# Modulated layer with mLSTM heads, causal pooling and gated convolutional feed-forward

A Trainium2 kernel in Tile, and a series of changes to it. Each change is traced through the code, then its result is given.

The kernel takes 2048 prompt tokens and 64 sample tokens through one layer in four groups of 512 tokens, the last of which also carries the sample tokens. Each weight block of `stream` is fetched into `raw` and split into `wh` and `wl`, and `gemm` multiplies high and low parts in three passes into PSUM tiles of tag `mm`, or `m2` in the down projection. Much of the remaining work is written as generators (`lstm`, `poolmix`, `norm1`, `ada`, `bcast` and others) that wait in the queues `bg` and are advanced by `tick`, `drain` and `gemm` between matmuls, so the order in which the code writes and reads a tile is decided by tick counts. The eight `hl` tags have two slots each and hold in turn the normed input, the mixer outputs `mix` and the feed-forward activations. Tile places the semaphores and reuses slots, and the second half reads `x2d` back from DRAM for the feed-forward part.

## The inputs

The reference program's inputs, by name, type and shape:

~~~text
x_prompt: float32 [1, 2048, 1024]
x_sample: float32 [1, 64, 1024]
state_pool: float32 [1, 1, 15, 512]
state_mlstm_C: float32 [1, 1, 4, 128, 128]
state_mlstm_n: float32 [1, 1, 4, 128]
state_mlstm_m: float32 [1, 1, 4]
state_conv: float32 [1, 1, 2, 5632]
c_prompt: float32 [1, 1024]
c_sample: float32 [1, 1024]
w_ada: float32 [1, 1024, 6144]
b_ada: float32 [1, 6144]
g_norm1: float32 [1, 1024]
w_in: float32 [1, 1024, 2568]
b_gate: float32 [1, 8]
w_pool: float32 [1, 4, 128, 128]
s_pool: float32 [1, 512]
g_head: float32 [1, 512]
w_out: float32 [1, 1024, 1024]
g_norm2: float32 [1, 1024]
w_up: float32 [1, 1024, 5632]
w_conv: float32 [1, 3, 5632]
b_conv: float32 [1, 5632]
w_down: float32 [1, 2816, 1024]
g_final: float32 [1024]
~~~

## The kernel

This version passes the check below.

~~~python
from contextlib import ExitStack
import numpy as np
import concourse.bass as bass
import concourse.tile as tile
from concourse import mybir
from concourse._compat import with_exitstack
F32 = mybir.dt.float32
F32R = mybir.dt.float32r
AF = mybir.ActivationFunctionType
ALU = mybir.AluOpType
PSUM = bass.MemoryType.PSUM
DRAM = bass.MemoryType.DRAM
P = 128
D = 1024
KD = D // P
TP, TS = 2048, 64
NTOK = TP + TS
GT = 512
NG = TP // GT
TMAX = GT + TS
NF = 22
PARTS = ((0, 8), (8, 16), (16, 22))
EPS = 1e-6
HD = 128
NH = 4
VC = (256, 264)
WN = 4 * 264
NEG = -1.0e30
V_G1, V_G2, V_GF, V_SP, V_GH = 0, 8, 16, 24, 28
V_BC, V_WC, V_BA, V_CP, V_SC = 32, 76, 208, 256, 272
NV = 360
C_ID, C_L127, C_L63, C_CNT = 0, 128, 256, 384
NCST = 448
@with_exitstack
def tile_layer(ctx: ExitStack, tc: tile.TileContext, xT, vecs, cst, rst, rowv, w_ada, w_qkou, w_v, w_pool,
               w_out, w_up, w_down, st_C, st_pool, yT, o_pool, o_C, o_m, o_conv):
    nc = tc.nc
    act, dve, pool, pe = nc.scalar, nc.vector, nc.gpsimd, nc.tensor
    cp = ctx.enter_context(tc.tile_pool(name="cp", bufs=1))
    wp = ctx.enter_context(tc.tile_pool(name="wp", bufs=3))
    hl = ctx.enter_context(tc.tile_pool(name="hl", bufs=2))
    sp = ctx.enter_context(tc.tile_pool(name="sp", bufs=7))
    sm = ctx.enter_context(tc.tile_pool(name="sm", bufs=2))
    pm = ctx.enter_context(tc.tile_pool(name="pm", bufs=4, space=PSUM))
    p2 = ctx.enter_context(tc.tile_pool(name="p2", bufs=4, space=PSUM))
    dr = ctx.enter_context(tc.tile_pool(name="dr", bufs=1, space=DRAM))
    def mm_ps():
        return pm.tile([P, 512], F32, tag="mm", name="mm")
    def m2_ps():
        return p2.tile([P, 512], F32, tag="m2", name="m2")
    def scr():
        return sp.tile([P, TMAX], F32, tag="scr", name="scr")
    bg = ([], [], [], [])
    def tick(i=0):
        q = bg[i]
        while q:
            try:
                next(q[0])
                return
            except StopIteration:
                q.pop(0)
    def drain(*which):
        for i in which or (0, 1, 2, 3):
            while bg[i]:
                tick(i)
    V = cp.tile([P, NV], F32, tag="V", name="V")
    nc.sync.dma_start(out=V, in_=vecs)
    C = cp.tile([P, NCST], F32, tag="C", name="C")
    nc.sync.dma_start(out=C, in_=cst[:, :NCST])
    RST = cp.tile([4, TMAX], F32, tag="RST", name="RST")
    nc.sync.dma_start(out=RST, in_=rst)
    RV = cp.tile([4, 3], F32, tag="RV", name="RV")
    nc.sync.dma_start(out=RV, in_=rowv)
    ident = C[:, C_ID:C_ID + P]
    ones = cp.tile([P, P], F32, tag="ones", name="ones")
    pool.memset(ones, 1.0)
    half = cp.tile([P, 8], F32, tag="half", name="half")
    pool.memset(half, -0.5)
    ones_r = cp.tile([P, P], F32R, tag="ones_r", name="ones_r")
    dve.tensor_copy(ones_r, ones)
    ident_r = cp.tile([P, P], F32R, tag="ident_r", name="ident_r")
    dve.tensor_copy(ident_r, ident)
    MOD = cp.tile([P, 6, KD, 2], F32, tag="MOD", name="MOD")
    G1 = cp.tile([P, KD, 2], F32, tag="G1", name="G1")
    G2 = cp.tile([P, KD, 2], F32, tag="G2", name="G2")
    GH = cp.tile([P, NH], F32, tag="GH", name="GH")
    dve.tensor_scalar(out=GH, in0=V[:, V_GH:V_GH + NH], scalar1=0.5, scalar2=None, op0=ALU.mult)
    CA = cp.tile([P, KD, 2], F32, tag="CA", name="CA")
    act.activation(CA.rearrange("p k s -> p s k"),
                   V[:, V_CP:V_CP + 16].rearrange("p (s k) -> p s k", s=2), AF.Silu)
    MR = cp.tile([P, 256], F32, tag="MR", name="MR")
    pool.memset(MR, 0.0)
    def modcol(m):
        return lambda k, s: MOD[:, m, k, s:s + 1]
    sh1, gt1, sh2, gt2 = modcol(0), modcol(2), modcol(3), modcol(5)
    def ada(m, bufs=None):
        ps = mm_ps()
        for k in range(KD):
            if bufs is None:
                raw = wp.tile([P, WN], F32, tag="raw", name="raw")
                nc.sync.dma_start(out=raw[:, :1024], in_=w_ada[m, k])
            else:
                raw = bufs[k]
            for j in range(4):
                pe.matmul(ps[32 * j:32 * j + 2, :256], CA[:, k, :], raw[:, j * 256:(j + 1) * 256],
                          start=(k == 0), stop=(k == KD - 1))
            yield
        for j in range(4):
            if j % 2 == 0:
                act.activation(MR[32 * j:32 * j + 2, :], ps[32 * j:32 * j + 2, :256], AF.Copy)
            else:
                dve.tensor_copy(MR[32 * j:32 * j + 2, :], ps[32 * j:32 * j + 2, :256])
        yield
        pt = m2_ps()
        for n in range(2):
            pe.transpose(pt[:, n * P:(n + 1) * P], MR[:, n * P:(n + 1) * P], ident)
        dst = MOD[:, m].rearrange("p (j n) s -> p j n s", n=2)
        bia = V[:, V_BA + m * 8:V_BA + (m + 1) * 8].rearrange("p (j n) -> p j n", n=2)
        for n in range(2):
            src = pt[:, n * P:(n + 1) * P].rearrange("p (j t) -> p j t", t=32)
            dve.tensor_tensor(out=dst[:, :, n, :], in0=src[:, :, 0:2],
                              in1=bia[:, :, n].unsqueeze(2).broadcast_to([P, 4, 2]), op=ALU.add)
        if m in (1, 4):
            Gt, v0 = (G1, V_G1) if m == 1 else (G2, V_G2)
            dve.scalar_tensor_tensor(out=Gt, in0=MOD[:, m], scalar=1.0,
                                     in1=V[:, v0:v0 + 8].unsqueeze(2).broadcast_to([P, KD, 2]),
                                     op0=ALU.add, op1=ALU.mult)
        yield
    class Grp:
        pass
    groups = []
    for g in range(NG):
        o = Grp()
        o.g, o.t0 = g, g * GT
        o.last = g == NG - 1
        o.T = TMAX if o.last else GT
        o.blks = [(0, 288), (288, 576)] if o.last else [(0, GT)]
        o.segs = [(0, GT, 0)] + ([(GT, TMAX, 1)] if o.last else [])
        o.chunks = [(c * P, P, 0) for c in range(4)] + ([(GT, TS, 1)] if o.last else [])
        o.tsegs = [(0, 4, P, 0)] + ([(4, 5, TS, 1)] if o.last else [])
        o.pieces = []
        for bi, (lo, hi) in enumerate(o.blks):
            for (a, b, s) in o.segs:
                l, h = max(lo, a), min(hi, b)
                if l < h:
                    o.pieces.append((bi, l - lo, h - lo, l, h, s))
        groups.append(o)
    U_ORDER = (3, 2, 1, 0)
    stream = []
    for g in range(NG):
        stream += [(w_v[hv][kh], 4 * VC[hv]) for hv in range(2) for kh in range(2)]
        stream += [(w_qkou[b + hd], 1024) for hd in range(NH) for b in (4, 8, 12)]
        stream += [(w_qkou[gi], 1024) for gi in U_ORDER]
        stream += [(w_out[n], 1024) for n in range(KD)]
    for g in range(NG):
        for (f0, f1_) in PARTS:
            for f in range(f0, f1_):
                stream += [(w_up[f], 1024), (w_up[NF + f], 1024)]
            stream += [(w_down[n, :, f0 * P:f1_ * P], (f1_ - f0) * P) for n in range(KD)]
    ready = []
    pos = [0]
    def fetch():
        if pos[0] < len(stream):
            src, n = stream[pos[0]]
            pos[0] += 1
            raw = wp.tile([P, WN], F32, tag="raw", name="raw")
            nc.sync.dma_start(out=raw[:, :n], in_=src)
            wh = wp.tile([P, WN], F32R, tag="wh", name="wh")
            act.activation(wh[:, :n], raw[:, :n], AF.Copy)
            wl = wp.tile([P, WN], F32R, tag="wl", name="wl")
            dve.tensor_tensor(out=wl[:, :n], in0=raw[:, :n], in1=wh[:, :n].bitcast(F32), op=ALU.subtract)
            ready.append((wh, wl))
    def get_w():
        while len(ready) < 2:
            n = len(ready)
            fetch()
            if len(ready) == n:
                break
        return ready.pop(0)
    PASSES = ((0, 0), (0, 1), (1, 0))
    def gemm(ps, W, mv, o, ks=None, first=True, last=True, order=None, late=None):
        order = order or list(range(len(mv)))
        ks = ks or order
        for k in ks:
            if late is not None and k == late:
                drain(0, 2)
            for pi, (a, b) in enumerate(PASSES):
                for bi, (lo, hi) in enumerate(o.blks):
                    pe.matmul(ps[bi][:, :hi - lo], W[a][:, k * P:(k + 1) * P], mv[k][:, b, lo:hi],
                              start=(k == order[0] and pi == 0), stop=(k == order[-1] and pi == 2))
            if order.index(k) in (1, 2, 4, 6, 7):
                tick(0)
        for i in (1, 3):
            tick(i)
        for gen in list(bg[2]):
            if next(gen, 0) == 0:
                bg[2].remove(gen)
    def hl_tile(k):
        return hl.tile([P, 2, TMAX], F32R, tag=f"hl{k}", name=f"hl{k}")
    def split(dst, src, w):
        act.activation(dst[:, 0, :w], src, AF.Copy)
        dve.tensor_tensor(out=dst[:, 1, :w], in0=src, in1=dst[:, 0, :w].bitcast(F32), op=ALU.subtract)
    def sq_acc(ssum, src, T, first):
        if first:
            act.activation(ssum[:, :T], src, AF.Square)
        else:
            s = scr()
            act.activation(s[:, :T], src, AF.Square)
            pool.tensor_tensor(out=ssum[:, :T], in0=ssum[:, :T], in1=s[:, :T], op=ALU.add)
    def ssum_tile():
        return sp.tile([P, TMAX], F32, tag="ssum", name="ssum", bufs=1)
    def rstd_cols(ssum, o, out):
        ps = m2_ps()
        for ti, (lo, n, s) in enumerate(o.chunks):
            pe.matmul(ps[:n, ti:ti + 1], ssum[:, lo:lo + n], ones[:, 0:1], start=True, stop=True)
        for (a, b, n, s) in o.tsegs:
            dve.tensor_scalar(out=out[:n, a:b], in0=ps[:n, a:b], scalar1=1.0 / D, scalar2=EPS,
                              op0=ALU.mult, op1=ALU.add)
            pool.tensor_tensor(out=out[:n, a:b], in0=out[:n, a:b], in1=half[:n, :b - a], op=ALU.pow)
    def bcast(rs, o, box):
        rb = sp.tile([P, TMAX], F32, tag="rb", name="rb", bufs=1)
        dg = scr()
        dh = sp.tile([P, TMAX], F32R, tag="scr", name="dh")
        dl = sp.tile([P, TMAX], F32R, tag="scr", name="dl")
        for (a, b, n, s) in o.tsegs:
            lo = a * P
            w = (b - a) * n
            v = dg[:n, lo:lo + w].rearrange("p (t c) -> p t c", c=n)
            dve.tensor_tensor(out=v, in0=ident[:n, :n].unsqueeze(1).broadcast_to([n, b - a, n]),
                              in1=rs[:n, a:b].unsqueeze(2).broadcast_to([n, b - a, n]), op=ALU.mult)
            act.activation(dh[:n, lo:lo + w], dg[:n, lo:lo + w], AF.Copy)
            dve.tensor_tensor(out=dl[:n, lo:lo + w], in0=dg[:n, lo:lo + w], in1=dh[:n, lo:lo + w].bitcast(F32),
                              op=ALU.subtract)
        yield
        yield
        for (a, b, n, s) in o.tsegs:
            lo = a * P
            w = (b - a) * n
            ps = m2_ps()
            pe.matmul(ps[:, :w], ones_r[:n, :], dh[:n, lo:lo + w], start=True, stop=False)
            pe.matmul(ps[:, :w], ones_r[:n, :], dl[:n, lo:lo + w], start=False, stop=True)
            act.activation(rb[:, lo:lo + w], ps[:, :w], AF.Copy)
        box.append(rb)
        yield
    def modulate(dst, x, k, rb, G, sh, o):
        t = scr()
        for (a, b, s) in o.segs:
            dve.scalar_tensor_tensor(out=t[:, a:b], in0=x[:, a:b], scalar=G[:, k, s:s + 1], in1=rb[:, a:b],
                                     op0=ALU.mult, op1=ALU.mult)
            act.activation(dst[:, 0, a:b], t[:, a:b], AF.Identity, bias=sh(k, s))
            dve.scalar_tensor_tensor(out=dst[:, 1, a:b], in0=t[:, a:b], scalar=sh(k, s),
                                     in1=dst[:, 0, a:b].bitcast(F32), op0=ALU.add, op1=ALU.subtract)
    x2d = dr.tile([KD, P, NTOK], F32, tag="x2d", name="x2d")
    RS2 = cp.tile([P, NG, 5], F32, tag="RS2", name="RS2")
    with ExitStack() as actx:
        a1 = actx.enter_context(tc.tile_pool(name="a1", bufs=1))
        a2 = actx.enter_context(tc.tile_pool(name="a2", bufs=2))
        def load_x(k, o):
            x = scr()
            nc.sync.dma_start(out=x[:, :o.T], in_=xT[k, :, o.t0:o.t0 + o.T])
            return x
        def norm1(o, box):
            ssum = ssum_tile()
            for k in range(KD):
                x = load_x(k, o)
                sq_acc(ssum, x[:, :o.T], o.T, k == 0)
                if k % 4 == 3:
                    yield
            yield
            rs = sm.tile([P, 5], F32, tag="rs", name="rs")
            rstd_cols(ssum, o, rs)
            yield
            yield
            yield from bcast(rs, o, box)
        def norm1_apply(o, box, h):
            for k in range(KD):
                x = load_x(k, o)
                d = hl_tile(k)
                modulate(d, x, k, box[0], G1, sh1, o)
                h.append(d)
                yield
        def big(k):
            return hl_tile(k).bitcast(F32).rearrange("p a t -> p (a t)")
        o0 = groups[0]
        x0, c1, c0 = [], [], []
        for k in range(KD):
            x0.append(big(k))
            nc.sync.dma_start(out=x0[k][:, :GT], in_=xT[k, :, 0:GT])
        for k in range(KD):
            c1.append(big(k))
            nc.sync.dma_start(out=c1[k][:, :1024], in_=w_ada[1, k])
        ssum = ssum_tile()
        for k in range(KD):
            sq_acc(ssum, x0[k][:, :GT], GT, k == 0)
        rs = sm.tile([P, 5], F32, tag="rs", name="rs")
        rstd_cols(ssum, o0, rs)
        for _ in ada(1, c1):
            pass
        for k in range(KD):
            c0.append(big(k))
            nc.sync.dma_start(out=c0[k][:, :1024], in_=w_ada[0, k])
        box, h = [], []
        for _ in bcast(rs, o0, box):
            pass
        for k in range(KD):
            dve.tensor_tensor(out=x0[k][:, :GT], in0=x0[k][:, :GT], in1=box[0][:, :GT], op=ALU.mult)
        for _ in ada(0, c0):
            pass
        for k in range(KD):
            d = hl_tile(k)
            act.activation(d[:, 0, :GT], x0[k][:, :GT], AF.Identity, scale=G1[:, k, 0:1], bias=sh1(k, 0))
            dve.tensor_scalar(out=x0[k][:, :GT], in0=x0[k][:, :GT], scalar1=G1[:, k, 0:1], scalar2=sh1(k, 0),
                              op0=ALU.mult, op1=ALU.add)
            dve.tensor_tensor(out=d[:, 1, :GT], in0=x0[k][:, :GT], in1=d[:, 0, :GT].bitcast(F32), op=ALU.subtract)
            h.append(d)
        WPO = a1.tile([P, 4, P], F32, tag="WPO", name="WPO")
        nc.sync.dma_start(out=WPO, in_=w_pool)
        mask_r = a1.tile([P, 512], F32R, tag="mask_r", name="mask_r")
        E_r = a1.tile([36, NH, P], F32R, tag="E_r", name="E_r")
        for (dst, c0, np_) in ((mask_r, 0, P), (E_r.rearrange("p h n -> p (h n)"), 512, 36)):
            t = scr()
            nc.sync.dma_start(out=t[:np_, :512], in_=cst[:np_, NCST + c0:NCST + c0 + 512])
            dve.tensor_copy(dst, t[:np_, :512])
        R4 = a1.tile([P, TMAX], F32, tag="R4", name="R4")
        pool.memset(R4, 0.0)
        RHL = a1.tile([36, TMAX], F32R, tag="RHL", name="RHL")
        pool.memset(RHL.bitcast(F32), 0.0)
        M = a1.tile([4, TMAX + 2], F32, tag="M", name="M")
        pool.memset(M[:, 0:1], 0.0)
        dve.tensor_copy(M[:, GT + 1:GT + 2], RV[:, 2:3])
        CS = a1.tile([P, 2, NH, 129], F32, tag="CS", name="CS")
        pool.memset(CS[:, 0], 0.0)
        nc.sync.dma_start(out=CS[:, 1], in_=st_C)
        UH = a1.tile([P, 2, 4, 16], F32, tag="UH", name="UH")
        pool.memset(UH[:, 0], 0.0)
        nc.sync.dma_start(out=UH[:, 1], in_=st_pool)
        PO = a1.tile([P, 2, 4, 15], F32, tag="PO", name="PO")
        def proj_v(o, h):
            nt = len(o.chunks)
            va = a1.tile([P, 5, NH, 129], F32, tag="va", name="va")
            pool.memset(va[:, :, :, 128:129], 1.0)
            gt = sm.tile([P, 5, 8], F32, tag="gt", name="gt")
            for hv in range(2):
                cols = VC[hv]
                ps = [mm_ps() if ti < 4 else m2_ps() for ti in range(nt)]
                for kh in range(2):
                    W = get_w()
                    for ti, (lo, n, s) in enumerate(o.chunks):
                        for k4 in range(4):
                            for pi, (a, b) in enumerate(PASSES):
                                pe.matmul(ps[ti][:n, :cols], h[4 * kh + k4][:, b, lo:lo + n],
                                          W[a][:, k4 * cols:(k4 + 1) * cols],
                                          start=(kh == 0 and k4 == 0 and pi == 0),
                                          stop=(kh == 1 and k4 == 3 and pi == 2))
                        tick(0)
                    tick(1)
                for ti, (lo, n, s) in enumerate(o.chunks):
                    if hv == 1:
                        dve.tensor_copy(gt[:n, ti, :], ps[ti][:n, 256:264])
                    act.activation(va[:n, ti, 2 * hv:2 * hv + 2, 0:128],
                                   ps[ti][:n, :256].rearrange("p (h v) -> p h v", v=128), AF.Copy)
            return va, gt
        def gate_rows(o, gt, cols):
            T = o.T
            ir, z = scr(), scr()
            for (a, b, n, s) in o.tsegs:
                pi_, pf_ = m2_ps(), m2_ps()
                for ti in range(a, b):
                    c0 = (ti - a) * n
                    pe.transpose(pi_[:4, c0:c0 + n], gt[:n, ti, 0:4], ident[:n, :n])
                    pe.transpose(pf_[:4, c0:c0 + n], gt[:n, ti, 4:8], ident[:n, :n])
                w = (b - a) * n
                act.activation(ir[:4, a * P:a * P + w], pi_[:4, :w], AF.Identity, bias=RV[:, 0:1])
                dve.tensor_scalar(out=z[:4, a * P:a * P + w], in0=pf_[:4, :w], scalar1=RV[:, 1:2], scalar2=None,
                                  op0=ALU.add)
            e = scr()
            dve.scalar_tensor_tensor(out=e[:4, :T], in0=z[:4, :T], scalar=-1.0, in1=z[:4, :T],
                                     op0=ALU.mult, op1=ALU.max)
            act.activation(e[:4, :T], e[:4, :T], AF.Exp, scale=-1.0)
            act.activation(e[:4, :T], e[:4, :T], AF.Ln, bias=1.0)
            lf = z
            dve.scalar_tensor_tensor(out=lf[:4, :T], in0=z[:4, :T], scalar=0.0, in1=e[:4, :T],
                                     op0=ALU.min, op1=ALU.subtract)
            b_ = scr()
            dve.tensor_tensor_scan(out=b_[:4, :T], data0=RST[:, :T], data1=lf[:4, :T], initial=0.0,
                                   op0=ALU.mult, op1=ALU.add)
            mo = [1, GT + 2]
            for (a, b, s) in o.segs:
                w = b - a
                m0 = mo[s]
                if s == 0 and o.g > 0:
                    dve.tensor_copy(M[:, 0:1], M[:, GT:GT + 1])
                dve.tensor_tensor_scan(out=M[:, m0:m0 + w], data0=lf[:4, a:b], data1=ir[:4, a:b],
                                       initial=M[:, m0 - 1:m0], op0=ALU.add, op1=ALU.max)
            cc = e
            dve.tensor_tensor(out=cc[:4, :T], in0=ir[:4, :T], in1=b_[:4, :T], op=ALU.subtract)
            act.activation(R4[0:4, :T], cc[:4, :T], AF.Copy)
            r = ir
            for (a, b, n, s) in o.tsegs:
                lo, w, m0 = a * P, (b - a) * n, mo[s]
                dve.tensor_tensor(out=r[:4, lo:lo + w], in0=b_[:4, lo:lo + w], in1=M[:, m0:m0 + w], op=ALU.subtract)
                act.activation(R4[64:68, lo:lo + w], M[:, m0:m0 + w], AF.Copy, scale=-1.0)
                def v3(ap):
                    return ap.rearrange("p (t c) -> p t c", c=n)
                mp = v3(M[:, m0 - 1:m0 - 1 + w])[:, :, 0:1].broadcast_to([4, b - a, n])
                dve.tensor_tensor(out=v3(R4[32:36, lo:lo + w]), in0=v3(r[:4, lo:lo + w]), in1=mp, op=ALU.add)
                rl = v3(r[:4, lo:lo + w])[:, :, n - 1:n].broadcast_to([4, b - a, n])
                dve.tensor_tensor(out=v3(R4[96:100, lo:lo + w]), in0=v3(cc[:4, lo:lo + w]), in1=rl, op=ALU.add)
            act.activation(RHL[0:4, :T], r[:4, :T], AF.Copy)
            dve.tensor_tensor(out=RHL[32:36, :T], in0=r[:4, :T], in1=RHL[0:4, :T].bitcast(F32), op=ALU.subtract)
            for _ in range(7):
                yield
            CL = sm.tile([P, 5, 4, 4], F32, tag="CL", name="CL")
            GL = sm.tile([P, 20], F32, tag="GL", name="GL")
            for (a, b, n, s) in o.tsegs:
                pt = m2_ps()
                for ti in range(a, b):
                    pe.transpose(pt[:n, (ti - a) * P:(ti - a + 1) * P], R4[:, ti * P:ti * P + n], ident)
                for qn in range(4):
                    src = pt[:n, :(b - a) * P].rearrange("p (t c) -> p t c", c=P)[:, :, 32 * qn:32 * qn + 4]
                    if qn == 0:
                        dve.tensor_copy(CL[:n, a:b, qn, :], src)
                    else:
                        act.activation(CL[:n, a:b, qn, :], src, AF.Exp)
            yield
            yield
            pb = m2_ps()
            for (a, b, n, s) in o.tsegs:
                sel = C[:n, (C_L127 if s == 0 else C_L63):][:, :P]
                pe.matmul(pb[:, 4 * a:4 * b], sel, CL[:n, a:b, 1, :], start=True, stop=True)
            dve.tensor_copy(GL[:, :4 * len(o.chunks)], pb[:, :4 * len(o.chunks)])
            cols += [CL, GL]
            yield
        def evac(o, ps, dst, fn, **kw):
            for bi, (lo, hi) in enumerate(o.blks):
                act.activation(dst[:, lo:hi], ps[bi][:, :hi - lo], fn, **kw)
        def proj(o, h):
            W = get_w()
            ps = [mm_ps() for _ in o.blks]
            gemm(ps, W, h, o)
            return ps
        def proj_qko(o, h):
            q = a2.tile([P, TMAX], F32, tag="q", name="q")
            evac(o, proj(o, h), q, AF.Copy)
            k = a2.tile([P, TMAX], F32, tag="k", name="k")
            evac(o, proj(o, h), k, AF.Copy, scale=HD ** -0.5)
            th = a2.tile([P, TMAX], F32, tag="th", name="th")
            evac(o, proj(o, h), th, AF.Tanh, scale=0.5)
            return q, k, th
        def lstm(o, hd, qko, va, cols, mix):
            T = o.T
            q, k, th = qko
            CL, GL = cols
            at = a2.tile([P, TMAX], F32, tag="at", name="at")
            kw = a2.tile([P, 5, P], F32, tag="kw", name="kw")
            nd = a2.tile([P, 5, 129], F32, tag="nd", name="nd")
            for (a, b, n, s) in o.tsegs:
                lo, w = a * P, (b - a) * n
                pr = m2_ps()
                pe.matmul(pr[:n, :w], E_r[:, hd, :n], RHL[:, lo:lo + w], start=True, stop=False)
                pe.matmul(pr[:n, :w], ident_r[:n, :n], mask_r[:n, :w], start=False, stop=True)
                for ti in range(a, b):
                    c0 = (ti - a) * n
                    act.activation(at[:n, ti * P:ti * P + n], pr[:n, c0:c0 + n], AF.Exp, bias=CL[:n, ti, 0, hd:hd + 1])
            yield
            for (a, b, n, s) in o.tsegs:
                lo, w = a * P, (b - a) * n
                pk = m2_ps()
                for ti in range(a, b):
                    pe.transpose(pk[:n, (ti - a) * P:(ti - a + 1) * P], k[:, ti * P:ti * P + n], ident)
                dve.tensor_tensor(out=kw[:n, a:b, :], in0=pk[:n, :(b - a) * P].rearrange("p (t c) -> p t c", c=P),
                                  in1=CL[:n, a:b, 3, hd:hd + 1].broadcast_to([n, b - a, P]), op=ALU.mult)
            yield
            for (a, b, n, s) in o.tsegs:
                lo, w = a * P, (b - a) * n
                pq = m2_ps()
                for ti in range(a, b):
                    c0 = (ti - a) * n
                    pe.matmul(pq[:n, c0:c0 + n], k[:, ti * P:ti * P + n], q[:, ti * P:ti * P + n],
                              start=True, stop=True)
                dve.tensor_tensor(out=at[:n, lo:lo + w], in0=at[:n, lo:lo + w], in1=pq[:n, :w], op=ALU.mult)
            yield
            yield
            yield
            sq = sm.tile([P, 5], F32, tag="sq", name="sq")
            for ti, (lo, n, s) in enumerate(o.chunks):
                pc = p2.tile([P, 3, 129], F32, tag="m2", name="pc")
                pe.matmul(pc[:, 2, :], kw[:n, ti, :], va[:n, ti, hd, :], start=True, stop=True)
                pe.matmul(pc[:n, 1, :], q[:, lo:lo + n], CS[:, s, hd, :], start=True, stop=True)
                pe.matmul(pc[:n, 0, :], at[:n, lo:lo + n], va[:n, ti, hd, :], start=True, stop=True)
                dve.scalar_tensor_tensor(out=CS[:, s, hd, :], in0=CS[:, s, hd, :],
                                         scalar=GL[:, ti * 4 + hd:ti * 4 + hd + 1], in1=pc[:, 2, :],
                                         op0=ALU.mult, op1=ALU.add)
                act.activation(nd[:n, ti, :], pc[:n, 0, :], AF.Copy)
                dve.scalar_tensor_tensor(out=nd[:n, ti, :], in0=pc[:n, 1, :], scalar=CL[:n, ti, 1, hd:hd + 1],
                                         in1=nd[:n, ti, :], op0=ALU.mult, op1=ALU.add)
                jk = sm.tile([P, P], F32, tag="jk", name="jk")
                act.activation(jk[:n, :], nd[:n, ti, 0:128], AF.Square, accum_out=sq[:n, ti:ti + 1])
                yield
            dd = sm.tile([P, 5], F32, tag="dd", name="dd")
            rc = sm.tile([P, 5], F32, tag="rc", name="rc")
            sf = sm.tile([P, 5], F32, tag="sf", name="sf")
            for (a, b, n, s) in o.tsegs:
                den = nd[:n, a:b, 128]
                dve.scalar_tensor_tensor(out=dd[:n, a:b], in0=den, scalar=-1.0, in1=den, op0=ALU.mult, op1=ALU.max)
                dve.tensor_tensor(out=dd[:n, a:b], in0=dd[:n, a:b], in1=CL[:n, a:b, 2, hd], op=ALU.max)
                dve.reciprocal(out=rc[:n, a:b], in_=dd[:n, a:b])
                dve.tensor_tensor(out=sf[:n, a:b], in0=rc[:n, a:b], in1=rc[:n, a:b], op=ALU.mult)
                dve.scalar_tensor_tensor(out=sf[:n, a:b], in0=sq[:n, a:b], scalar=1.0 / HD, in1=sf[:n, a:b],
                                         op0=ALU.mult, op1=ALU.mult)
                dve.tensor_scalar(out=sf[:n, a:b], in0=sf[:n, a:b], scalar1=EPS, scalar2=None, op0=ALU.add)
                pool.tensor_tensor(out=sf[:n, a:b], in0=sf[:n, a:b], in1=half[:n, :b - a], op=ALU.pow)
                dve.tensor_tensor(out=sf[:n, a:b], in0=sf[:n, a:b], in1=rc[:n, a:b], op=ALU.mult)
                hs = nd[:n, a:b, 0:128]
                dve.tensor_tensor(out=hs, in0=hs, in1=sf[:n, a:b].unsqueeze(2).broadcast_to([n, b - a, P]),
                                  op=ALU.mult)
            for _ in range(4 - len(o.segs)):
                yield
            yield
            hp = scr()
            for (a, b, n, s) in o.tsegs:
                lo, w = a * P, (b - a) * n
                ph = m2_ps()
                for ti in range(a, b):
                    c0 = (ti - a) * n
                    pe.transpose(ph[:, c0:c0 + n], nd[:n, ti, 0:128], ident[:n, :n])
                act.activation(hp[:, lo:lo + w], ph[:, :w], AF.Copy, scale=GH[:, hd:hd + 1])
            dve.scalar_tensor_tensor(out=hp[:, :T], in0=th[:, :T], scalar=1.0, in1=hp[:, :T],
                                     op0=ALU.add, op1=ALU.mult)
            split(mix, hp[:, :T], T)
            yield
        UE = 16 + GT + 16 + TS
        def poolmix(o, gi, ps, mix):
            w = 2 << gi
            u = a1.tile([P, UE], F32, tag="u", name="u")
            s1 = a1.tile([P, UE], F32, tag="s1", name="s1")
            s2 = a1.tile([P, UE], F32, tag="s2", name="s2")
            E = UE if o.last else 16 + GT
            pool.tensor_copy(u[:, 0:16], UH[:, 0, gi, :])
            uo = (16, GT + 32)
            for (bi, pa, pb, a, b, s) in o.pieces:
                d0 = uo[s] + a - (GT if s else 0)
                act.activation(u[:, d0:d0 + b - a], ps[bi][:, pa:pb], AF.Copy)
            if o.last:
                pool.tensor_copy(u[:, 16 + GT:32 + GT], UH[:, 1, gi, :])
                pool.tensor_copy(PO[:, 0, gi, :], u[:, GT + 1:GT + 16])
                pool.tensor_copy(PO[:, 1, gi, :], u[:, UE - 15:UE])
            else:
                pool.tensor_copy(UH[:, 0, gi, :], u[:, GT:GT + 16])
            cur, sh, st = u, 1, 1
            bufs = [s1, s2]
            for i in range(gi + 1):
                nx = bufs[i % 2]
                pool.tensor_tensor(out=nx[:, st:E], in0=cur[:, st:E], in1=cur[:, st - sh:E - sh], op=ALU.add)
                cur = nx
                sh *= 2
                st += sh
            yield
            df = scr()
            for (a, b, s) in o.segs:
                d0 = uo[s]
                n = b - a
                if o.g == 0:
                    dve.tensor_tensor(out=df[:, 0:16], in0=cur[:, 16:32],
                                      in1=C[:, C_CNT + 16 * gi:C_CNT + 16 * gi + 16], op=ALU.mult)
                    dve.tensor_tensor(out=df[:, 0:16], in0=df[:, 0:16], in1=u[:, 16:32], op=ALU.subtract)
                    a, d0, n = 16, 32, n - 16
                dve.scalar_tensor_tensor(out=df[:, a:b], in0=cur[:, d0:d0 + n], scalar=1.0 / w, in1=u[:, d0:d0 + n],
                                         op0=ALU.mult, op1=ALU.subtract)
            yield
            sc = V[:, V_SP + gi:V_SP + gi + 1]
            for (lo, hi) in o.blks:
                pp = m2_ps()
                pe.matmul(pp[:, :hi - lo], WPO[:, gi, :], df[:, lo:hi], start=True, stop=True)
                act.activation(mix[:, 0, lo:hi], pp[:, :hi - lo], AF.Copy, scale=sc)
                dve.scalar_tensor_tensor(out=mix[:, 1, lo:hi], in0=pp[:, :hi - lo], scalar=sc,
                                         in1=mix[:, 0, lo:hi].bitcast(F32), op0=ALU.mult, op1=ALU.subtract)
            yield
        def stat2(o, ssum):
            yield
            yield
            rstd_cols(ssum, o, RS2[:, o.g, :])
            yield
        def outproj(o, mix):
            ssum = ssum_tile()
            for n in range(KD):
                x = load_x(n, o)
                W = get_w()
                ps = [mm_ps() for _ in o.blks]
                gemm(ps, W, mix, o, order=[4, 5, 6, 7, 3, 2, 1, 0], late=1 if n == 0 else None)
                for (bi, pa, pb, a, b, s) in o.pieces:
                    dve.scalar_tensor_tensor(out=x[:, a:b], in0=ps[bi][:, pa:pb], scalar=gt1(n, s), in1=x[:, a:b],
                                             op0=ALU.mult, op1=ALU.add)
                nc.sync.dma_start(out=x2d[n, :, o.t0:o.t0 + o.T], in_=x[:, :o.T])
                sq_acc(ssum, x[:, :o.T], o.T, n == 0)
            bg[0].append(stat2(o, ssum))
        for o in groups:
            drain(1)
            va, gt = proj_v(o, h)
            drain(0)
            if o.g < 3:
                bg[3].append(ada(2 + o.g))
            elif o.g == 3:
                pass
            cols = []
            bg[0].append(gate_rows(o, gt, cols))
            mix = [hl_tile(k) for k in range(KD)]
            box, hn = [], []
            for hd in range(NH):
                qko = proj_qko(o, h)
                if hd == 0:
                    drain(0)
                bg[0].append(lstm(o, hd, qko, va, cols, mix[4 + hd]))
                if hd == 1 and o.g == 0:
                    bg[3].append(ada(5))
                if hd == 0 and not o.last:
                    bg[1].append(norm1(groups[o.g + 1], box))
            for gi in U_ORDER:
                ps = proj(o, h)
                pg = poolmix(o, gi, ps, mix[gi])
                next(pg)
                bg[2].append(pg)
            drain(1)
            if not o.last:
                bg[1].append(norm1_apply(groups[o.g + 1], box, hn))
            outproj(o, mix)
            h = hn
        drain()
        nc.sync.dma_start(out=o_pool, in_=PO)
        nc.sync.dma_start(out=o_C, in_=CS)
        nc.sync.dma_start(out=o_m[0], in_=M[:, GT:GT + 1])
        nc.sync.dma_start(out=o_m[1], in_=M[:, TMAX + 1:TMAX + 2])
    with ExitStack() as fctx:
        f1 = fctx.enter_context(tc.tile_pool(name="f1", bufs=1))
        f2 = fctx.enter_context(tc.tile_pool(name="f2", bufs=2))
        UC = f1.tile([P, 2 * NF, 2], F32, tag="UC", name="UC")
        pool.memset(UC, 0.0)
        OC = f1.tile([P, 2, 2 * NF, 2], F32, tag="OC", name="OC")
        EX = 2 + GT + 2 + TS
        def conv(o, f, ps, tag):
            ext = f2.tile([P, EX], F32, tag="e" + tag, name="e" + tag)
            pool.tensor_copy(ext[:, 0:2], UC[:, f, :])
            uo = (2, GT + 4)
            for (bi, pa, pb, a, b, s) in o.pieces:
                d0 = uo[s] + a - (GT if s else 0)
                act.activation(ext[:, d0:d0 + b - a], ps[bi][:, pa:pb], AF.Copy)
            if o.last:
                pool.tensor_copy(ext[:, GT + 2:GT + 4], V[:, V_SC + 2 * f:V_SC + 2 * f + 2])
                pool.tensor_copy(OC[:, 0, f, :], ext[:, GT:GT + 2])
                pool.tensor_copy(OC[:, 1, f, :], ext[:, EX - 2:EX])
            else:
                pool.tensor_copy(UC[:, f, :], ext[:, GT:GT + 2])
            E = EX - 2 if o.last else GT
            t = f2.tile([P, EX], F32, tag="t" + tag, name="t" + tag)
            def wc(j):
                return V[:, V_WC + 44 * j + f:V_WC + 44 * j + f + 1]
            act.activation(t[:, :E], ext[:, 2:2 + E], AF.Identity, scale=wc(2), bias=V[:, V_BC + f:V_BC + f + 1])
            for j in (1, 0):
                dve.scalar_tensor_tensor(out=t[:, :E], in0=ext[:, j:j + E], scalar=wc(j), in1=t[:, :E],
                                         op0=ALU.mult, op1=ALU.add)
            return t
        def up(o, h, f, tag):
            W = get_w()
            ps = [mm_ps() for _ in o.blks]
            gemm(ps, W, h, o)
            return conv(o, f, ps, tag)
        def load_x2(o):
            x3 = []
            for k in range(KD):
                x = f2.tile([P, TMAX], F32, tag=f"x{k}", name=f"x{k}")
                nc.sync.dma_start(out=x[:, :o.T], in_=x2d[k, :, o.t0:o.t0 + o.T])
                x3.append(x)
            return x3
        def norm2_apply(o, x3, box, h):
            for k in range(KD):
                d = hl_tile(k)
                modulate(d, x3[k], k, box[0], G2, sh2, o)
                h.append(d)
                yield
        def final(o, x3, ssum):
            T = o.T
            yield
            rs = sm.tile([P, 5], F32, tag="rs", name="rs")
            rstd_cols(ssum, o, rs)
            yield
            yield
            box = []
            yield from bcast(rs, o, box)
            rb = box[0]
            for k in range(KD):
                dve.scalar_tensor_tensor(out=x3[k][:, :T], in0=x3[k][:, :T], scalar=V[:, V_GF + k:V_GF + k + 1],
                                         in1=rb[:, :T], op0=ALU.mult, op1=ALU.mult)
                nc.sync.dma_start(out=yT[k, :, o.t0:o.t0 + T], in_=x3[k][:, :T])
                if k % 2:
                    yield
        x3 = load_x2(groups[0])
        box, h = [], []
        bg[0].append(bcast(RS2[:, 0, :], groups[0], box))
        drain()
        bg[0].append(norm2_apply(groups[0], x3, box, h))
        drain()
        for o in groups:
            T = o.T
            for pi, (f0, f1_) in enumerate(PARTS):
                nf = f1_ - f0
                lastp = pi == len(PARTS) - 1
                av = []
                if lastp and not o.last:
                    drain(0)
                    x3n = load_x2(groups[o.g + 1])
                    box, hn = [], []
                    bg[0].append(bcast(RS2[:, o.g + 1, :], groups[o.g + 1], box))
                for f in range(f0, f1_):
                    ta = up(o, h, f, "a")
                    tg = up(o, h, NF + f, "g")
                    E = EX - 2 if o.last else GT
                    act.activation(tg[:, :E], tg[:, :E], AF.Silu)
                    pr = scr()
                    pool.tensor_tensor(out=pr[:, :GT], in0=ta[:, :GT], in1=tg[:, :GT], op=ALU.mult)
                    if o.last:
                        pool.tensor_tensor(out=pr[:, GT:T], in0=ta[:, GT + 2:E], in1=tg[:, GT + 2:E], op=ALU.mult)
                    d = hl_tile(f - f0)
                    split(d, pr[:, :T], T)
                    av.append(d)
                if lastp and not o.last:
                    drain(0)
                    bg[1].append(norm2_apply(groups[o.g + 1], x3n, box, hn))
                if lastp:
                    ssum = ssum_tile()
                def down_evac(n, ps):
                    for (bi, pa, pb, a, b, s) in o.pieces:
                        dve.scalar_tensor_tensor(out=x3[n][:, a:b], in0=ps[bi][:, pa:pb], scalar=gt2(n, s),
                                                 in1=x3[n][:, a:b], op0=ALU.mult, op1=ALU.add)
                    if lastp:
                        sq_acc(ssum, x3[n][:, :T], T, n == 0)
                order = list(range(nf))
                Ws = [get_w(), get_w()]
                pss = [[m2_ps() for _ in o.blks] for _ in Ws]
                for W, ps in zip(Ws, pss):
                    gemm(ps, W, av, o, ks=order[:-1], order=order)
                for n, (W, ps) in enumerate(zip(Ws, pss)):
                    gemm(ps, W, av, o, ks=order[-1:], order=order)
                    down_evac(n, ps)
                for n in range(2, KD):
                    W = get_w()
                    ps = [m2_ps() for _ in o.blks]
                    gemm(ps, W, av, o)
                    down_evac(n, ps)
            drain()
            bg[0].append(final(o, x3, ssum))
            if not o.last:
                x3, h = x3n, hn
        drain()
        nc.sync.dma_start(out=o_conv, in_=OC)
def _constants():
    c = np.zeros((P, NCST + 1024), np.float32)
    c[:, C_ID:C_ID + P] = np.eye(P)
    c[127, C_L127:C_L127 + P] = 1.0
    c[63, C_L63:C_L63 + P] = 1.0
    for g in range(4):
        cnt = np.minimum(2 << g, np.arange(16) + 1).astype(np.float32)
        c[:, C_CNT + 16 * g:C_CNT + 16 * g + 16] = np.float32(1.0) / cnt
    s = np.arange(P)
    m = np.where(s[:, None] > s[None, :], NEG, 0.0)
    c[:, NCST:NCST + 512] = np.tile(m, (1, 4))
    for h in range(NH):
        c[h, NCST + 512 + h * P:NCST + 512 + (h + 1) * P] = 1.0
        c[32 + h, NCST + 512 + h * P:NCST + 512 + (h + 1) * P] = 1.0
    return c
def kernel(**inputs):
    import concourse.bacc as _bacc
    import concourse.tile as _tile
    from concourse.bass_utils import run_bass_kernel_spmd as _run
    i = {k: np.asarray(v) for k, v in inputs.items()}
    def col(a):
        return a.reshape(-1, P).T
    def blocks(w, nk):
        nb = w.shape[1] // P
        return np.ascontiguousarray(w.reshape(nk, P, nb, P).transpose(2, 1, 0, 3)).reshape(nb, P, nk * P)
    w_in = i["w_in"][0]
    v_cols = [w_in[:, 1536:1792], np.concatenate([w_in[:, 1792:2048], w_in[:, 2560:2568]], 1)]
    sc = i["state_conv"][0, 0].reshape(2, 44, P).transpose(2, 1, 0).reshape(P, 88)
    arrays = {
        "xT": np.concatenate([i["x_prompt"][0], i["x_sample"][0]], 0).T.reshape(KD, P, NTOK),
        "vecs": np.concatenate([
            col(i["g_norm1"][0]), col(i["g_norm2"][0]), col(i["g_final"]), col(i["s_pool"][0]), col(i["g_head"][0]),
            col(i["b_conv"][0]), col(i["w_conv"][0]), col(i["b_ada"][0]), col(i["c_prompt"][0]),
            col(i["c_sample"][0]), sc], 1),
        "cst": _constants(),
        "rst": np.tile((np.arange(TMAX) % P != 0).astype(np.float32), (4, 1)),
        "rowv": np.stack([i["b_gate"][0, :4], i["b_gate"][0, 4:], i["state_mlstm_m"][0, 0]], 1),
        "w_ada": i["w_ada"][0].reshape(KD, P, 6, 1024).transpose(2, 0, 1, 3),
        "w_qkou": blocks(np.concatenate([w_in[:, :1536], w_in[:, 2048:2560]], 1), KD),
        "w_v0": v_cols[0].reshape(2, 4, P, 256).transpose(0, 2, 1, 3).reshape(2, P, 1024),
        "w_v1": v_cols[1].reshape(2, 4, P, 264).transpose(0, 2, 1, 3).reshape(2, P, 1056),
        "w_pool": i["w_pool"][0].transpose(1, 0, 2),
        "w_out": blocks(i["w_out"][0], KD),
        "w_up": blocks(i["w_up"][0], KD),
        "w_down": blocks(i["w_down"][0], NF),
        "st_C": np.concatenate([i["state_mlstm_C"][0, 0].transpose(2, 0, 1),
                                i["state_mlstm_n"][0, 0].T[:, :, None]], 2),
        "st_pool": np.pad(i["state_pool"][0, 0].T.reshape(4, P, 15).transpose(1, 0, 2), ((0, 0), (0, 0), (1, 0))),
    }
    arrays = {k: np.ascontiguousarray(v) for k, v in arrays.items()}
    outs = {"yT": (KD, P, NTOK), "o_pool": (P, 2, 4, 15), "o_C": (P, 2, NH, 129), "o_m": (2, NH, 1),
            "o_conv": (P, 2, 2 * NF, 2)}
    nc = _bacc.Bacc("TRN2", target_bir_lowering=False, num_devices=1)
    a = {k: nc.dram_tensor(k, v.shape, mybir.dt.from_np(v.dtype), kind="ExternalInput").ap() for k, v in arrays.items()}
    w_v = (a.pop("w_v0"), a.pop("w_v1"))
    b = {k: nc.dram_tensor(k, s, F32, kind="ExternalOutput").ap() for k, s in outs.items()}
    with _tile.TileContext(nc) as tc:
        tile_layer(tc, w_v=w_v, **a, **b)
    r = _run(nc, [arrays], core_ids=[0]).results[0]
    y = r["yT"].reshape(D, NTOK).T
    res = [np.ascontiguousarray(y[:TP])[None], np.ascontiguousarray(y[TP:])[None]]
    for s in range(2):
        Cn = r["o_C"][:, s]
        res += [
            np.ascontiguousarray(r["o_pool"][:, s].transpose(2, 1, 0).reshape(15, 512))[None, None],
            np.ascontiguousarray(Cn[:, :, :128].transpose(1, 2, 0))[None, None],
            np.ascontiguousarray(Cn[:, :, 128].T)[None, None],
            np.ascontiguousarray(r["o_m"][s, :, 0])[None, None],
            np.ascontiguousarray(r["o_conv"][:, s].transpose(2, 1, 0).reshape(2, 5632))[None, None],
        ]
    return tuple(res)
~~~

## The check

Each version is built for the chip and then run in the instruction-level simulator with its race detector on. The run must end, and the outputs must be finite and agree with the reference within bounds. A version can fail by a data race (a PSUM bank conflict among them), a semaphore race, a deadlock, NaN or inf, wrong values, a read of memory that it has not written, or a refusal by the build. The simulator fills memory that was never written with NaN and refuses most reads of bytes that still belong to an earlier tile. Tile gives a tile its slot at its first write; tiles of one tag take their slots in the order in which the code first writes them, while other ready work may be reordered; a deadlock over slots is found when the kernel is built.

## Change 1, to the kernel above

~~~diff
--- before.py
+++ after.py
@@ -279,40 +279,17 @@
                 modulate(d, x, k, box[0], G1, sh1, o)
                 h.append(d)
                 yield
-        def big(k):
-            return hl_tile(k).bitcast(F32).rearrange("p a t -> p (a t)")
-        o0 = groups[0]
-        x0, c1, c0 = [], [], []
-        for k in range(KD):
-            x0.append(big(k))
-            nc.sync.dma_start(out=x0[k][:, :GT], in_=xT[k, :, 0:GT])
-        for k in range(KD):
-            c1.append(big(k))
-            nc.sync.dma_start(out=c1[k][:, :1024], in_=w_ada[1, k])
-        ssum = ssum_tile()
-        for k in range(KD):
-            sq_acc(ssum, x0[k][:, :GT], GT, k == 0)
-        rs = sm.tile([P, 5], F32, tag="rs", name="rs")
-        rstd_cols(ssum, o0, rs)
-        for _ in ada(1, c1):
-            pass
-        for k in range(KD):
-            c0.append(big(k))
-            nc.sync.dma_start(out=c0[k][:, :1024], in_=w_ada[0, k])
         box, h = [], []
-        for _ in bcast(rs, o0, box):
-            pass
-        for k in range(KD):
-            dve.tensor_tensor(out=x0[k][:, :GT], in0=x0[k][:, :GT], in1=box[0][:, :GT], op=ALU.mult)
-        for _ in ada(0, c0):
-            pass
-        for k in range(KD):
-            d = hl_tile(k)
-            act.activation(d[:, 0, :GT], x0[k][:, :GT], AF.Identity, scale=G1[:, k, 0:1], bias=sh1(k, 0))
-            dve.tensor_scalar(out=x0[k][:, :GT], in0=x0[k][:, :GT], scalar1=G1[:, k, 0:1], scalar2=sh1(k, 0),
-                              op0=ALU.mult, op1=ALU.add)
-            dve.tensor_tensor(out=d[:, 1, :GT], in0=x0[k][:, :GT], in1=d[:, 0, :GT].bitcast(F32), op=ALU.subtract)
-            h.append(d)
+        bg[0].append(norm1(groups[0], box))
+        tick(0)
+        tick(0)
+        bg[1].append(ada(1))
+        drain(1)
+        drain(0)
+        bg[1].append(ada(0))
+        drain(1)
+        bg[0].append(norm1_apply(groups[0], box, h))
+        drain(0)
         WPO = a1.tile([P, 4, P], F32, tag="WPO", name="WPO")
         nc.sync.dma_start(out=WPO, in_=w_pool)
         mask_r = a1.tile([P, 512], F32R, tag="mask_r", name="mask_r")
@@ -479,7 +456,6 @@
                     pe.matmul(pq[:n, c0:c0 + n], k[:, ti * P:ti * P + n], q[:, ti * P:ti * P + n],
                               start=True, stop=True)
                 dve.tensor_tensor(out=at[:n, lo:lo + w], in0=at[:n, lo:lo + w], in1=pq[:n, :w], op=ALU.mult)
-            yield
             yield
             yield
             sq = sm.tile([P, 5], F32, tag="sq", name="sq")
~~~

The hand-scheduled prologue that staged x and the `w_ada` rows in `hl` slots is replaced by `norm1`, `ada(1)`, `ada(0)` and `norm1_apply` generators, and `lstm` loses one `yield`. Two things are to be checked: whether `box[0]`, `G1` and the `sh1` columns are all written before `modulate` reads them, and whether `lstm` reads each `q`, `k` and `th` before `a2` reuses its slot.

`norm1` yields after `k` 3 and after `k` 7, so the two `tick(0)` calls run all eight squares into `ssum`. `drain(1)` then runs `ada(1)` to its end, and its branch `if m in (1, 4)` writes `G1`. `drain(0)` finishes `norm1`, whose `bcast` ends in `box.append(rb)`. The second `drain(1)` runs `ada(0)`, which writes the `MOD[:, 0]` columns behind `sh1`. Only afterwards is `norm1_apply` queued and drained, so `modulate` finds `box[0]`, `G1` and `sh1` written, and all eight `h` tiles exist before `proj_v`.

`lstm` now has 13 yields: 4 up to the scores, 4 for the chunks, 4 before `hp`, and 1 at the end. In the last group the split is 4, 5, 3 and 1. Each `gemm` ticks queue 0 five times, so the three in `proj_qko` of the next head give 15 ticks, and step 13 holds the last read of `th`. Head `hd` has therefore read `q`, `k` and `th` before head `hd + 2` writes the two-slot tags again.

Verdict: it passes the check.

Result: the version passed the check.

## Change 2, to the kernel above

~~~diff
--- before.py
+++ after.py
@@ -183,7 +183,7 @@
         ks = ks or order
         for k in ks:
             if late is not None and k == late:
-                drain(0, 2)
+                drain(0)
             for pi, (a, b) in enumerate(PASSES):
                 for bi, (lo, hi) in enumerate(o.blks):
                     pe.matmul(ps[bi][:, :hi - lo], W[a][:, k * P:(k + 1) * P], mv[k][:, b, lo:hi],
~~~

The `late` branch of `gemm` now drains only queue 0, where it drained queues 0 and 2 before. Two things are to be checked: whether `poolmix` has written `mix[1]` and `mix[0]` before the first `gemm` of `outproj` reads them, and whether each `poolmix` left in `bg[2]` reads its `u` and `df` before later tiles take those slots.

Each `proj` in the `U_ORDER` loop ends in a `gemm` that steps every generator in `bg[2]` once, and `next(pg)` has already run the first step of each new `poolmix`. The third step writes `mix`. Index 3 gets it in the `proj` of index 1, and index 2 in the `proj` of index 0. On entry to `outproj`, index 1 has done two steps and index 0 one; `drain(1)` touches neither.

In group 0 the first `gemm` of `outproj` takes 4, 5, 6, 7, 3, 2 and reaches `k == 1`, where `drain(0)` leaves both standing. The matmuls then read `mv[1][:, b, lo:hi]`, yet the step that writes `mix[1]` comes only after the `k` loop. The bytes read still belong to an earlier `hl1` tile. `mix[0]` is unwritten too, but it is read one position later.

The scratch tiles hold. Index 1 reads `u` in its second step, before `next(pg)` of index 0 rewrites that single slot, and each `df` keeps its `scr` slot until its matmul.

Verdict: it reads memory that it has not written, or goes out of bounds.

Result: the version read memory that it had not written, or went out of bounds.

~~~text
RuntimeError: Attempt to read data for sbuf tensor hl1_596 (id: 95) accessed memory that's potentially conflicting with
  - hl1_113 (line 199, id: 22)
~~~

## Change 3, on top of change 1

~~~diff
--- before.py
+++ after.py
@@ -50,7 +50,7 @@
         return p2.tile([P, 512], F32, tag="m2", name="m2")
     def scr():
         return sp.tile([P, TMAX], F32, tag="scr", name="scr")
-    bg = ([], [], [], [])
+    bg = ([], [], [])
     def tick(i=0):
         q = bg[i]
         while q:
@@ -60,7 +60,7 @@
             except StopIteration:
                 q.pop(0)
     def drain(*which):
-        for i in which or (0, 1, 2, 3):
+        for i in which or (0, 1, 2):
             while bg[i]:
                 tick(i)
     V = cp.tile([P, NV], F32, tag="V", name="V")
@@ -188,13 +188,10 @@
                 for bi, (lo, hi) in enumerate(o.blks):
                     pe.matmul(ps[bi][:, :hi - lo], W[a][:, k * P:(k + 1) * P], mv[k][:, b, lo:hi],
                               start=(k == order[0] and pi == 0), stop=(k == order[-1] and pi == 2))
-            if order.index(k) in (1, 2, 4, 6, 7):
+            if order.index(k) % 2 == 1:
                 tick(0)
-        for i in (1, 3):
-            tick(i)
-        for gen in list(bg[2]):
-            if next(gen, 0) == 0:
-                bg[2].remove(gen)
+        tick(1)
+        tick(2)
     def hl_tile(k):
         return hl.tile([P, 2, TMAX], F32R, tag=f"hl{k}", name=f"hl{k}")
     def split(dst, src, w):
@@ -490,8 +487,8 @@
                 hs = nd[:n, a:b, 0:128]
                 dve.tensor_tensor(out=hs, in0=hs, in1=sf[:n, a:b].unsqueeze(2).broadcast_to([n, b - a, P]),
                                   op=ALU.mult)
-            for _ in range(4 - len(o.segs)):
-                yield
+            yield
+            yield
             yield
             hp = scr()
             for (a, b, n, s) in o.tsegs:
@@ -531,7 +528,6 @@
                 cur = nx
                 sh *= 2
                 st += sh
-            yield
             df = scr()
             for (a, b, s) in o.segs:
                 d0 = uo[s]
@@ -563,7 +559,7 @@
                 x = load_x(n, o)
                 W = get_w()
                 ps = [mm_ps() for _ in o.blks]
-                gemm(ps, W, mix, o, order=[4, 5, 6, 7, 3, 2, 1, 0], late=1 if n == 0 else None)
+                gemm(ps, W, mix, o, order=[4, 5, 6, 7, 3, 2, 1, 0], late=0 if n == 0 else None)
                 for (bi, pa, pb, a, b, s) in o.pieces:
                     dve.scalar_tensor_tensor(out=x[:, a:b], in0=ps[bi][:, pa:pb], scalar=gt1(n, s), in1=x[:, a:b],
                                              op0=ALU.mult, op1=ALU.add)
@@ -575,7 +571,7 @@
             va, gt = proj_v(o, h)
             drain(0)
             if o.g < 3:
-                bg[3].append(ada(2 + o.g))
+                bg[1].append(ada(2 + o.g))
             elif o.g == 3:
                 pass
             cols = []
@@ -588,8 +584,8 @@
                     drain(0)
                 bg[0].append(lstm(o, hd, qko, va, cols, mix[4 + hd]))
                 if hd == 1 and o.g == 0:
-                    bg[3].append(ada(5))
-                if hd == 0 and not o.last:
+                    bg[1].append(ada(5))
+                if hd == 2 and not o.last:
                     bg[1].append(norm1(groups[o.g + 1], box))
             for gi in U_ORDER:
                 ps = proj(o, h)
~~~

The four background queues become three, `gemm` ticks at odd positions and steps one `poolmix` per call, several `yield`s change, `late` becomes 0, and `norm1` is queued at head 2. Two things are to be checked: whether `mix[1]` is written before the first `gemm` of `outproj` reads it, and whether the fourth head's `lstm` has written `mix[7]` before that `gemm` reads it.

With one `yield` gone, the first step of `poolmix` runs through `df` and the second writes `mix`. `next(pg)` does the first step, and `tick(2)` at the end of the following `proj` does the second; a later tick pops a finished generator and steps the next one in the same call. So `mix[3]`, `mix[2]` and `mix[1]` are written at the ends of the projections of indices 2, 1 and 0. `mix[0]` is written by `drain(0, 2)` at `k == 0`, the last position of the order.

Queue 0 now gets 4 ticks per `gemm`, 12 per `proj_qko`. In groups 0 to 2 `lstm` has 4 + 4 + 3 + 1 = 12 steps, so each head ends within the next, and the fourth ends inside the 16 ticks of the `U_ORDER` loop. In the last group it has 13 steps and falls back one per head: three steps of head 2 and 13 of head 3 fill those 16 ticks exactly. `mix[7]` is written before `outproj` starts.

Queue 1 holds `ada` and `norm1` together, and `drain(1)` empties it before `outproj` reads `gt1`.

Verdict: it passes the check.

Result: the version passed the check.

## Change 4, on top of change 3

~~~diff
--- before.py
+++ after.py
@@ -93,14 +93,11 @@
     def modcol(m):
         return lambda k, s: MOD[:, m, k, s:s + 1]
     sh1, gt1, sh2, gt2 = modcol(0), modcol(2), modcol(3), modcol(5)
-    def ada(m, bufs=None):
+    def ada(m):
         ps = mm_ps()
         for k in range(KD):
-            if bufs is None:
-                raw = wp.tile([P, WN], F32, tag="raw", name="raw")
-                nc.sync.dma_start(out=raw[:, :1024], in_=w_ada[m, k])
-            else:
-                raw = bufs[k]
+            raw = wp.tile([P, WN], F32, tag="raw", name="raw")
+            nc.sync.dma_start(out=raw[:, :1024], in_=w_ada[m, k])
             for j in range(4):
                 pe.matmul(ps[32 * j:32 * j + 2, :256], CA[:, k, :], raw[:, j * 256:(j + 1) * 256],
                           start=(k == 0), stop=(k == KD - 1))
@@ -487,8 +484,8 @@
                 hs = nd[:n, a:b, 0:128]
                 dve.tensor_tensor(out=hs, in0=hs, in1=sf[:n, a:b].unsqueeze(2).broadcast_to([n, b - a, P]),
                                   op=ALU.mult)
-            yield
-            yield
+            for _ in range(4 - len(o.segs)):
+                yield
             yield
             hp = scr()
             for (a, b, n, s) in o.tsegs:
~~~

The `bufs` parameter of `ada` is removed, and two fixed `yield`s in `lstm` become `4 - len(o.segs)` of them. Two things are to be checked: whether the ticks before `outproj` suffice for the fourth head's `lstm` to write `mix[7]` before it is read, and whether `lstm` reads each `q`, `k` and `th` before `proj_qko` writes their slots two heads later.

`4 - len(o.segs)` is 3 in groups 0 to 2 and 2 in the last group. `lstm` therefore has 4 + 4 + 4 + 1 = 13 steps in the first three groups and 4 + 5 + 3 + 1 = 13 in the last. `proj_qko` gives 3 × 4 = 12 ticks of queue 0, and the queue is drained before the first head's `lstm` enters it, so the work falls back one step per head. When the `U_ORDER` loop begins, head 2 has done 10 steps and head 3 none. The four projections give 16 ticks: 3 for head 2 and 13 for head 3. Step 13 contains `split(mix, hp[:, :T], T)`, so `mix[7]` is written in the last `proj`, before `outproj` reads it.

Head 0 reads `th` in step 13, at the first tick of head 2, and head 1 at the second tick of head 3. Both lie inside the first `gemm` of that `proj_qko`, before its first `evac`. `q` and `k` are last read in the score and chunk steps, which are earlier. The two slots of each tag hold.

Every `ada` call passes `m` alone.

Verdict: it passes the check.

Result: the version passed the check.
